# A change to a kernel

A Trainium2 kernel in Tile for eight cores. Each change is traced through the code before it is run; then its result is given, and at the end why.

## The inputs

From the reference program:

~~~python
D_MODEL = 1024
BATCH = 1
SEQ = 512
DEPTH = 1
HEAD_DIM = 64
N_FOX_HEADS = 8
N_DIL_HEADS = 8
FOX_WIDTH = N_FOX_HEADS * HEAD_DIM
DIL_WIDTH = N_DIL_HEADS * HEAD_DIM
MIX_WIDTH = FOX_WIDTH + DIL_WIDTH
IN_WIDTH = 3 * FOX_WIDTH + N_FOX_HEADS + 3 * DIL_WIDTH
DILATION_PATTERNS = ((128, 1), (512, 4), (2048, 16))
Q_BLOCK = 128
RMS_EPS = 1e-6
NEG_INF = -1e30
PEER_HEADS = 8
PEER_NKEYS = 128
PEER_EXPERTS = PEER_NKEYS * PEER_NKEYS
PEER_TOPK = 16
PEER_QDIM = 256
PEER_HALF = PEER_QDIM // 2
PEER_CHUNK = 128
kernel_name = "hybrid_fox_dilated_peer_block"
_drawn_inputs = setup_float32
def setup_float32(seed: int = 0) -> dict:
    key = jax.random.key(0)
    ks = jax.random.split(key, 14)
    f32 = jnp.float32
    sd = D_MODEL ** -0.5
    x = jax.random.normal(ks[0], (BATCH, SEQ, D_MODEL), f32)
    norm1_g = 1.0 + 0.05 * jax.random.normal(ks[1], (DEPTH, D_MODEL), f32)
    w_in = jnp.concatenate([
        sd * jax.random.normal(ks[2], (DEPTH, D_MODEL, 3 * FOX_WIDTH), f32),
        0.1 * sd * jax.random.normal(ks[3], (DEPTH, D_MODEL, N_FOX_HEADS), f32),
        sd * jax.random.normal(ks[4], (DEPTH, D_MODEL, 3 * DIL_WIDTH), f32),
    ], axis=-1)
    b_forget = 3.0 + 0.1 * jax.random.normal(ks[5], (DEPTH, N_FOX_HEADS), f32)
    w_out = MIX_WIDTH ** -0.5 * jax.random.normal(ks[6], (DEPTH, MIX_WIDTH, D_MODEL), f32)
    norm2_g = 1.0 + 0.05 * jax.random.normal(ks[7], (DEPTH, D_MODEL), f32)
    peer_wq = sd * jax.random.normal(ks[8], (DEPTH, D_MODEL, PEER_HEADS * PEER_QDIM), f32)
    peer_subkeys = PEER_HALF ** -0.5 * jax.random.normal(ks[9], (DEPTH, PEER_HEADS, 2, PEER_NKEYS, PEER_HALF), f32)
    peer_u = sd * jax.random.normal(ks[10], (DEPTH, PEER_EXPERTS, D_MODEL), f32)
    peer_v = (PEER_HEADS ** -0.5) * jax.random.normal(ks[11], (DEPTH, PEER_EXPERTS, D_MODEL), f32)
    normf_g = 1.0 + 0.05 * jax.random.normal(ks[12], (D_MODEL,), f32)
    return {"x": x, "norm1_g": norm1_g, "w_in": w_in, "b_forget": b_forget, "w_out": w_out,
            "norm2_g": norm2_g, "peer_wq": peer_wq, "peer_subkeys": peer_subkeys,
            "peer_u": peer_u, "peer_v": peer_v, "normf_g": normf_g}
def setup_float32(seed=0):
    import zlib
    import numpy as np
    out = dict(_drawn_inputs(seed))
    spreads = {}
    factors = {'b_forget': 23.76}
    for name, (base, spread) in spreads.items():
        noise = np.random.default_rng([zlib.crc32(name.encode()), seed]).standard_normal(out[name].shape)
        drawn = base * np.exp(spread * noise) if base else spread * noise
        out[name] = __import__('jax').numpy.asarray(drawn.astype(out[name].dtype))
    for name, factor in factors.items():
        out[name] = (out[name] * factor).astype(out[name].dtype)
    return out
def setup_inputs():
    return {k: jnp.asarray(v).astype(jnp.bfloat16) for k, v in setup_float32(0).items()}
~~~

## The kernel

This version passes the check below. Parts that the changes do not touch are left out, as marked.

~~~python
import contextlib
import numpy as np
import ml_dtypes
from concourse import bass, mybir
F32 = mybir.dt.float32
BF = mybir.dt.bfloat16
U32 = mybir.dt.uint32
ALU = mybir.AluOpType
ACTF = mybir.ActivationFunctionType
AX = mybir.AxisListType
GROUPS = [list(range(8))]
ALL = ("core_a", "core_b", "hbm")
EPS = 1e-6
BIG = 1e30
def input_shard_spec():
    return {
        "b_forget": (None, ALL),
        "peer_wq": (None, None, ALL),
        "peer_subkeys": (None, ALL, None, None, None),
        "peer_u": (None, ALL, None),
        "peer_v": (None, ALL, None),
    }
def _dil_tables():
    dist = 384 + np.arange(128)[:, None] - np.arange(512)[None, :]
    mult = ((dist <= 128).astype(np.int32) + (dist % 4 == 0) + (dist % 16 == 0)) * (dist >= 0)
    out = np.empty((8, 128, 512), np.float32)
    for h in range(8):
        bias = np.log(np.maximum(mult, 1)) - 2.0 ** (-(h + 1)) * dist
        out[h] = -np.where(mult > 0, bias, -BIG)
    return out.reshape(8 * 128, 512)
def kernel(tc, ins, outs):
# ... lines 32 to 36 left out
    iot8 = np.tile(np.repeat(np.arange(128), 8), (128, 1))
# ... lines 38 to 41 left out
    cf = np.tile(np.arange(128), (128, 2)).astype(np.uint32).view(np.float32)
# ... lines 43 to 52 left out
    with tc.sbuf_pool(name="const", bufs=1) as cp, tc.sbuf_pool(name="big", bufs=1) as bp, \
            tc.sbuf_pool(name="work", bufs=2) as wp, tc.sbuf_pool(name="ov", bufs=1) as ov, \
            tc.psum_pool(name="pst", bufs=2) as pst, tc.psum_pool(name="psa", bufs=3) as psa, tc.psum_pool(name="psu", bufs=1) as psu, \
            tc.psum_pool(name="psb", bufs=2) as psb:
        nc.scalar.preload_act_table_set("natural_log_exp_and_others")
        xs = [ov.tile([128, 2, 1024], BF, name=f"x_sb{h}", offset=32768 + 4096 * h) for h in range(2)]
        cbf_sb = cp.tile([128, 512], BF, name="cbf_sb")
        def load_x(t):
            nc.sync.dma_start(out=xs[t // 2][:, t % 2, :], in_=x[128 * t:128 * (t + 1), :])
# ... lines 62 to 66 left out
        grows = cp.tile([8, 128], BF, name="grows")
        nc.gpsimd.dma_start(out=grows[0:8, :], in_=ins["norm1_g"][0].rearrange("(o p) -> o p", p=128))
        g2row = cp.tile([1, 1024], BF, name="g2row")
        nc.gpsimd.dma_start(out=g2row[:], in_=ins["norm2_g"][0:1, :])
        g2p = cp.tile([1, 1024], BF, name="g2p")
# ... lines 72 to 74 left out
        bfor_b = cp.tile([128, 1], BF, name="bfor_b")
        nc.gpsimd.dma_start(out=bfor_b[:], in_=ins["b_forget"][0:1, :].broadcast_to([128, 1]))
        bfor = cp.tile([128, 1], F32, name="bfor")
        nc.gpsimd.tensor_copy(bfor[:], bfor_b[:])
        sel32 = cp.tile([128, 128], F32, name="sel32")
        w_sb = ov.tile([128, 8, 385], BF, name="w_sb", offset=57344)
        def load_w(i, c0, n):
            nc.sync.dma_start(out=w_sb[:, :, i:i + n],
                              in_=w_in[:, bass.ds(sp * n + c0, n)].rearrange("(o p) c -> p o c", p=128))
# ... lines 84 to 88 left out
        dil_sb = cp.tile([128, 512], F32, name="dil_sb")
# ... lines 90 to 92 left out
        wo_sb = ov.tile([128, 8, 1024], BF, name="wo_sb", offset=98304)
# ... lines 94 to 98 left out
        xos = [bp.tile([32, 1024], BF, name=f"xo_sb{h}") for h in range(2)]
# ... lines 100 to 102 left out
        u_sb = [ov.tile([128, 16, 256], BF, name=f"u_sb{b}", offset=8192 * b) for b in range(4)]
        wq_sb = bp.tile([128, 8, 256], BF, name="wq_sb")
        sk_sb = bp.tile([128, 2, 128], BF, name="sk_sb")
        cf_sb = cp.tile([128, 256], F32, name="cf_sb")
        iotau_sb = cf_sb[:].bitcast(U32).rearrange("p (a b) -> p a b", a=2)
        gfb = cp.tile([16, 1024], BF, name="gfb")
        iota_sb = cp.tile([128, 128, 8], BF, name="iota_sb")
        def load_u(lo, hi, hold=None):
            for b in range(lo, hi):
                if hold is not None:
                    nc.gpsimd.tensor_copy(u_sb[b // 2][0:1, 8 * (b % 2), 0:1], hold)
                for g in range(4):
                    nc.sync.dma_start(out=u_sb[b // 2][32 * g:32 * g + 32, 8 * (b % 2):8 * (b % 2) + 8, :],
                                      in_=u_loc[256 * b:256 * (b + 1), 256 * g:256 * g + 256].rearrange(
                                          "(e j) w -> j e w", j=32))
        epsc = cp.tile([128, 1], F32, name="epsc")
        nc.vector.memset(epsc[:], EPS)
        warm = cp.tile([128, 512], BF, name="warm")
        nc.vector.memset(warm[:], 0.0)
        def warm_up(n, after=None):
            wps = psa.tile([128, 512], F32, name="wps", tag="psa")
            for _ in range(n):
                with (tc.issue_after(after.ins) if after is not None else contextlib.nullcontext()):
                    last = nc.tensor.matmul(wps[:], lhsT=warm[:, 0:128], rhs=warm[:], start=True, stop=True)
            return last
        warm_up(9)
        def pin(after):
            return tc.issue_after(after.ins) if after is not None else contextlib.nullcontext()
        def rms_rstd(dst, ssq, n):
            nc.scalar.activation(dst, ssq, ACTF.Ln, bias=epsc[0:n, :], scale=1.0 / 1024)
            nc.scalar.activation(dst, dst, ACTF.Exp, scale=-0.5)
        def norm1(h):
            xn = ov.tile([128, 2, 1024], BF, name=f"xn{h}", offset=40960 + 4096 * h)
            tps = [(psb if h and d else psa).tile([128, 4, 2, 128], BF, name="tp", tag="psb" if h and d else "psa")
                   for d in range(2)]
            for tl in range(2):
                xt = xs[h][:, tl, :]
                junk = ov.tile([128, 1024], BF, name="junk", offset=65536 + 2048 * (2 * h + tl))
                ss = cp.tile([128, 2], F32, name=f"ss{h}{tl}")
                rstd = cp.tile([128, 1], F32, name=f"rstd{h}{tl}")
                nc.scalar.activation(junk[:, 0:512], xt[:, 0:512], ACTF.Square, accum_out=ss[:, 0:1])
                nc.vector.tensor_tensor_reduce(out=junk[:, 512:1024], in0=xt[:, 512:1024], in1=xt[:, 512:1024],
                                               scale=1.0, scalar=0.0, op0=ALU.mult, op1=ALU.add,
                                               accum_out=ss[:, 1:2])
                nc.vector.tensor_tensor(out=ss[:, 0:1], in0=ss[:, 0:1], in1=ss[:, 1:2], op=ALU.add)
# ... lines 148 to 151 left out
            return tps
        def evac_g(dst, ps, d, act):
            if act:
                return nc.scalar.activation(dst, ps, ACTF.Copy, scale=gT[:, d:d + 1])
            else:
                return nc.vector.tensor_scalar(out=dst, in0=ps, scalar1=gT[:, d:d + 1], scalar2=None, op0=ALU.mult)
        xnTs = [ov.tile([128, 8, 256], BF, name=f"xnT{h}", offset=49152 + 4096 * h) for h in range(2)]
        def evac1(h, tps):
            for d in range(8):
                evac_g(xnTs[h][:, d, :], tps[d // 4][:, d % 4].rearrange("p t c -> p (t c)"), d, d // 4)
        qTs = [bp.tile([128, 256], BF, name=f"qT{h}") for h in range(2)]
        kTs = [bp.tile([128, 256], BF, name=f"kT{h}") for h in range(2)]
        def proj_qk(h, i, dst, after=None):
            pool, tag = (pst, "pst") if (h, i) == (0, 0) else (psb, "psb")
            ps = pool.tile([128, 256], F32, name="ps_qk", tag=tag)
            with pin(after):
                for d in range(8):
                    nc.tensor.matmul(ps[:], lhsT=w_sb[:, d, 128 * i:128 * i + 128], rhs=xnTs[h][:, d, :],
                                     start=(d == 0), stop=(d == 7))
            if h == 1:
                nc.scalar.activation(dst[:], ps[:], ACTF.Copy, scale=-0.125 if i == 0 else 1.0)
            elif i == 0:
                nc.vector.tensor_scalar(out=dst[:], in0=ps[:], scalar1=-0.125, scalar2=None, op0=ALU.mult)
            else:
                nc.vector.tensor_copy(dst[:], ps[:])
        cb = cp.tile([128, 512], F32, name="cb")
        def forget(h, after=None):
            z_ps = (psa if h else psu).tile([128, 256], F32, name="z_ps", tag="psa" if h else "psu")
# ... lines 180 to 182 left out
            az = wp.tile([128, 256], F32, name="az", bufs=1)
            zm = wp.tile([128, 256], F32, name="zm", bufs=1)
            nc.scalar.activation(az[:], z_ps[:], ACTF.Abs, bias=bfor[:])
            with pin(after):
                nc.vector.tensor_scalar(out=zm[:], in0=z_ps[:], scalar1=bfor[:], scalar2=0.0, op0=ALU.add, op1=ALU.min)
            nc.scalar.activation(az[:], az[:], ACTF.Exp, scale=-1.0)
            lnz = nc.scalar.activation(az[:], az[:], ACTF.Ln, bias=1.0)
            with pin(after):
                nc.vector.tensor_tensor_scan(out=cb[:, 256 * h:256 * h + 256], data0=zm[:], data1=az[:],
                                           initial=cb[:, 255:256] if h else 0.0, op0=ALU.add,
                                           op1=ALU.subtract)
            return lastz, lnz
        vaug = bp.tile([128, 4, 2, 65], BF, name="vaug")
        nc.gpsimd.memset(vaug[:, :, :, 64:65], 1.0)
        def proj_v(ts, pool, tag, copy, after=None):
            n = len(ts)
            v_ps = pool.tile([128, n, 128], F32, name="v_ps", tag=tag)
            with pin(after):
                for k, t in enumerate(ts):
                    for d in range(8):
                        last = nc.tensor.matmul(v_ps[:, k, :], lhsT=xnTs[t // 2][:, d, 128 * (t % 2):128 * (t % 2) + 128],
                                                rhs=w_sb[:, d, 256:384], start=(d == 0), stop=(d == 7))
            copy(vaug[:, ts[0]:ts[0] + n, :, 0:64], v_ps[:].rearrange("p t (a b) -> p t a b", a=2))
            return last
        def scores(qb, hd, after=None):
            W = 128 * (qb + 1)
            pr = slice(64 * hd, 64 * hd + 64)
            s_ps = psa.tile([128, 512], F32, name="s_ps", tag="psa")
            lq = qTs[qb // 2][pr, 128 * (qb % 2):128 * (qb % 2) + 128]
            with pin(after):
                if qb > 1:
                    nc.tensor.matmul(s_ps[:, 0:256], lhsT=lq, rhs=kTs[0][pr, :], start=True, stop=True)
                k0 = 256 * (qb // 2)
                last = nc.tensor.matmul(s_ps[:, k0:W], lhsT=lq, rhs=kTs[qb // 2][pr, 0:W - k0], start=True,
                                        stop=(hd == 1))
                if hd == 0:
                    last = nc.tensor.matmul(s_ps[:, W - 128:W], lhsT=ident, rhs=mask_sb, start=False, stop=True)
            return s_ps, last
        os_ = [bp.tile([128, 2, 128], BF, name=f"o_sb{h}") for h in range(2)]
        lastexp = [None]
        lastred = [None]
        def att_p(qb, hd, s_ps, after=None, afterv=None):
            W = 128 * (qb + 1)
            s_sb = wp.tile([128, 512], F32, name="s_sb", bufs=3)
            nm = wp.tile([128, 1], F32, name="nm", bufs=4)
            bias = cb[:, 0:W] if hd == 0 else dil_sb[:, 512 - W:512]
            with pin(afterv):
                lastred[0] = nc.vector.tensor_tensor_reduce(out=s_sb[:, 0:W], in0=s_ps[:, 0:W], in1=bias, scale=1.0, scalar=3e38,
                                               op0=ALU.add, op1=ALU.min, accum_out=nm[:])
            p_sb = wp.tile([128, 512], BF, name="p_sb", bufs=4)
            with pin(after):
                lastexp[0] = nc.scalar.activation(p_sb[:, 0:W], s_sb[:, 0:W], ACTF.Exp, bias=nm[:], scale=-1.0)
            return p_sb
        def att_t(qb, p_sb, after=None, afterc=None):
            W = 128 * (qb + 1)
            pt_ps = pst.tile([128, 512], BF, name="pt_ps", tag="pst")
            with pin(after):
                for kb in range(qb + 1):
                    last = nc.tensor.transpose(pt_ps[:, 128 * kb:128 * kb + 128], p_sb[:, 128 * kb:128 * kb + 128],
                                               ident)
            pT = wp.tile([128, 512], BF, name="pT", bufs=3)
            with pin(afterc):
                nc.vector.tensor_copy(pT[:, 0:W], pt_ps[:, 0:W])
            return pT, last
        def att_o(qb, hd, pT, o_ps, after=None):
            with pin(after):
                for kb in range(qb + 1):
                    last = nc.tensor.matmul(o_ps[:, qb % 2, hd, :], lhsT=pT[:, 128 * kb:128 * kb + 128],
                                            rhs=vaug[:, kb, hd, :], start=(kb == 0), stop=(kb == qb))
            return last
        def att_z(h, o_ps, after=None):
            rz = wp.tile([128, 2, 2, 1], F32, name="rz", bufs=2)
            with pin(after):
                nc.vector.reciprocal(rz[:], o_ps[:, :, :, 64:65])
            return nc.vector.tensor_tensor(out=os_[h][:].rearrange("p t (a b) -> p t a b", a=2), in0=o_ps[:, :, :, 0:64],
                                    in1=rz[:].broadcast_to([128, 2, 2, 64]), op=ALU.mult)
        mxs = [ov.tile([16, 8, 2, 128], BF, name=f"mx{h}", offset=40960 + 4096 * h) for h in range(2)]
        xgs = [ov.tile([128, 2, 1024], BF, name=f"xg{h}", offset=49152 + 4096 * h) for h in range(2)]
        hs = [bp.tile([128, 256], F32, name=f"h_sb{h}") for h in range(2)]
        xn2s = [bp.tile([32, 1024], BF, name=f"xn2{h}") for h in range(2)]
        def e1(h):
            mx = mxs[h]
            with tc.collective(replica_groups=GROUPS, shared_outs=[mx[:]], sems=1, stream=f"e1{h}") as cc:
                inc = cc.remote_dma_broadcast_einops(mx[:], os_[h][:], remote_sem=cc.sems[0],
                                                     rearrange="R (S p) t h -> S p R t h")
                cc.wait_inc(cc.sems[0], inc, acquire=[mx[:]])
        lastmt = [None]
        def mix_t(h, after=None):
            mt_ps = pst.tile([128, 8, 2, 16], BF, name="mt_ps", tag="pst")
            with pin(after):
                for r in range(8):
                    for t in range(2):
                        last = nc.tensor.transpose(mt_ps[:, r, t, :], mxs[h][:, r, t, :], ident[0:16, 0:16])
            mT = bp.tile([128, 8, 32], BF, name=f"mT{h}")
            lastmt[0] = (nc.scalar.copy if h else nc.vector.tensor_copy)(mT[:], mt_ps[:].rearrange("p r t q -> p r (t q)"))
            return mT, last
        def out_proj(h, mT, after=None):
            hp = [psb.tile([128, 256], F32, name="h_ps", tag="psb") for n in range(2)]
            with pin(after):
                for c in range(4):
                    nc.tensor.matmul(hp[c // 2][32 * c:32 * c + 32, :], lhsT=ident[0:32, 0:32],
                                     rhs=xos[h][:, 256 * c:256 * c + 256], start=True, stop=False)
                for r in range(8):
                    for c in range(4):
                        lastp = nc.tensor.matmul(hp[c // 2][32 * c:32 * c + 32, :], lhsT=mT[:, r, :],
                                                 rhs=wo_sb[:, r, 256 * c:256 * c + 256], start=False, stop=(r == 7))
            return hp, lastp
        def norm2(h, hp, lastp, later=None, afterv=None):
            junk2 = wp.tile([128, 256], BF, name="junk2", bufs=1)
            sq = cp.tile([128, 1], F32, name=f"sq{h}")
            for n in range(2):
                pr = slice(64 * n, 64 * n + 64)
                nc.scalar.activation(junk2[pr, :], hp[n][pr, :], ACTF.Square, accum_out=sq[pr, :])
            sq_ps = pst.tile([128, 1], F32, name="sq_ps", tag="pst")
            if later:
                lastp = later(lastp)
            with tc.issue_after(lastp.ins):
                lastp = nc.tensor.matmul(sq_ps[:], lhsT=sel32[:], rhs=sq[:], start=True, stop=True)
            rstd2 = cp.tile([128, 1], F32, name=f"rstd2{h}")
            rms_rstd(rstd2[:], sq_ps[:], 128)
            for c in range(4):
                pr = slice(32 * c, 32 * c + 32)
                dst = xn2s[h][:].rearrange("p (c b g j) -> p g c b j", c=4, b=2, g=4)[:, c]
                src = hp[c // 2][pr, :].rearrange("p (c j b) -> p c b j", c=4, b=2)
                if c > 1:
                    aft1 = nc.scalar.activation(dst, src, ACTF.Copy, scale=rstd2[pr, :])
                else:
                    with pin(afterv):
                        aft0 = nc.vector.tensor_scalar(out=dst, in0=src, scalar1=rstd2[pr, :],
                                                       scalar2=None, op0=ALU.mult)
            return lastp, aft0, aft1
        lasth = [None]
        def keep_h(h, hp, aft):
            with tc.issue_after(aft.ins):
                nc.scalar.copy(hs[h][0:64, :], hp[0][0:64, :])
                lasth[0] = nc.scalar.copy(hs[h][64:128, :], hp[1][64:128, :])
        def e2(h):
            xg = xgs[h]
            with tc.collective(replica_groups=GROUPS, shared_outs=[xg[:]], sems=1, stream=f"e2{h}") as cc:
                inc = cc.remote_dma_broadcast_einops(xg[:], xn2s[h][:], remote_sem=cc.sems[0],
                                                     repeat="R (t p) d -> S (R p) t d", sizes={"t": 2})
                cc.wait_inc(cc.sems[0], inc, acquire=[xg[:]])
        xTs = [bp.tile([128, 8, 256], BF, name=f"xT{h}") for h in range(2)]
        lastev = [None, None]
        def tok_t(h, after=None):
            with pin(after):
                for dd in range(4):
                    pool, tag = (psb, "psb") if (dd > 1) != (h == 1) else (psa, "psa")
                    tp = pool.tile([128, 2, 2, 128], BF, name="tp", tag=tag)
                    for e in range(2):
                        d = 2 * dd + e
                        for t in range(2):
                            last = nc.tensor.transpose(tp[:, e, t, :], xgs[h][:, t, 128 * d:128 * d + 128], ident)
                    for e in range(2):
                        d = 2 * dd + e
                        lastev[dd % 2] = evac_g(xTs[h][:, d, :], tp[:, e].rearrange("p t c -> p (t c)"), d + 8, dd % 2)
            return last
        uT = ov.tile([128, 16, 4, 128, 2], BF, name="uT", offset=65536)
        def u_block(i, after=None):
            with pin(after):
                src = u_sb[i // 4][:, 4 * (i % 4):4 * (i % 4) + 4, :].rearrange("p e w -> p (e w)").bitcast(U32)
                dst = uT[:, i].rearrange("p c e b -> p (c e b)").bitcast(U32)
                last = nc.vector.transpose(out=dst.rearrange("p (c e k) -> p e c k", c=4, e=4),
                                    in_=src.rearrange("p (e c k) -> p e c k", e=4, c=4))
            return last
        tps = norm1(0)
        tps1 = norm1(1)
        gps = pst.tile([128, 8], BF, name="gps", tag="pst")
        nc.tensor.transpose(gps[:], grows[:], ident[0:8, 0:8])
        gT = cp.tile([128, 16], F32, name="gT")
        nc.vector.tensor_copy(gT[:, 0:8], gps[:])
        evac1(0, tps)
        evac1(1, tps1)
# ... lines 356 to 358 left out
        lastz, lnz = forget(0)
        sa = [scores(*ua[k], lastz)[0] for k in range(2)]
        proj_v([0, 1], psb, "psb", nc.scalar.copy)
        o_a = psu.tile([128, 2, 2, 65], F32, name="o_ps", tag="psu")
        pts = []
        for hd in (1, 0):
            pt_ps = pst.tile([128, 3, 128], BF, name="pt_ps", tag="pst")
            pts.append(pt_ps)
            for k in range(2):
                s_ps = sa[k] if hd else scores(1 - k, 0)[0]
                p_sb = att_p(1 - k, hd, s_ps, lnz)
                for kb in range(2 - k):
                    lastpt = nc.tensor.transpose(pt_ps[:, 2 * k + kb, :], p_sb[:, 128 * kb:128 * kb + 128], ident)
        for hd in (1, 0):
            pT = wp.tile([128, 512], BF, name="pT", bufs=3)
# ... lines 374 to 379 left out
        proj_qk(1, 0, qTs[1])
        sA, last = scores(3, 1)
        sB, last = scores(2, 1, last)
        e1(0)
        load_u(0, 1, os_[0][0:1, 0, 0:1])
        nc.gpsimd.tensor_copy(wq_sb[0:1, 0, 0:1], os_[0][0:1, 0, 0:1])
        for g in range(4):
            nc.sync.dma_start(out=wq_sb[32 * g:32 * g + 32].rearrange("j (c b) k -> j c (b k)", b=2),
                              in_=wq_loc[256 * g:256 * g + 256, :].rearrange("(c j b) k -> j c (b k)", c=4, b=2))
        load_u(1, 2, os_[0][0:1, 0, 0:1])
        o_b = psu.tile([128, 2, 2, 65], F32, name="o_ps", tag="psu")
        pA = att_p(3, 1, sA)
        mT, last = mix_t(0, last)
        pB = att_p(2, 1, sB, None, lastmt[0])
        last = proj_v([2], psa, "psa", nc.scalar.copy, last)
        hp, last = out_proj(0, mT, last)
        last = proj_v([3], psa, "psa", nc.scalar.copy, last)
        sC, last = scores(3, 0, last)
        ha = norm2(0, hp, last)
        gps2 = pst.tile([128, 8], F32, name="gps2", tag="pst")
        last = ha[0]
        for d in range(8):
            with pin(last):
                last = nc.tensor.matmul(gps2[:, d:d + 1], lhsT=g2p[:, 128 * d:128 * d + 128], rhs=ident[0:1, 0:1],
                                        start=True, stop=True)
        nc.scalar.copy(gT[:, 8:16], gps2[:])
        sD, last = scores(2, 0, last)
        pC = att_p(3, 0, sC, ha[2])
        pD = att_p(2, 0, sD)
        keep_h(0, hp, lastexp[0])
        tA, last = att_t(3, pA, last)
        tB, last = att_t(2, pB, last)
        last = warm_up(2, last)
        tC, last = att_t(3, pC, last)
        last = att_o(3, 1, tA, o_b, last)
        last = att_o(2, 1, tB, o_b, last)
        tD, last = att_t(2, pD, last)
        last = att_o(3, 0, tC, o_b, last)
        last = lasta = att_o(2, 0, tD, o_b, last)
        e2(0)
        nc.gpsimd.tensor_copy(sk_sb[0:1, 0, 0:1], xn2s[0][0:1, 1023:1024])
        nc.sync.dma_start(out=sk_sb[:], in_=sk_loc.rearrange("h k d -> k h d"))
        nc.gpsimd.tensor_copy(cf_sb[0:1, 0:1], xn2s[0][0:1, 1023:1024])
        nc.sync.dma_start(out=cf_sb[:], in_=c_f[:, :])
        load_u(2, 3, xn2s[0][0:1, 1023:1024])
        v_sb = [ov.tile([128, 4, 1024], BF, name=f"v_sb{b}", offset=8192 * b) for b in range(4)]
        def load_v(b):
            nc.gpsimd.tensor_copy(v_sb[b][0:1, 0, 0:1], xTs[1][0:1, 0, 0:1] if b < 2 else rts[1][0:1, 1, 47:48])
            nc.sync.dma_start(out=v_sb[b][:], in_=v_loc[512 * b:512 * (b + 1), :].rearrange("(i p) d -> p i d", p=128))
        rects = [(0, 1, 16), (1, 1, 8), (2, 2, 5), (4, 4, 3), (8, 8, 1)]
        NC_ = sum(n * b for _, n, b in rects)
        rrs = []
        rts = []
        def route_q(half, q2, p, after=None, ds=range(8), ps=None):
            pool, tag = (pst, "pst") if p else (psu, "psu") if half else (psa, "psa")
            if ps is None:
                ps = pool.tile([128, 256], F32, name="ps_q2", tag=tag)
            with pin(after):
                for d in ds:
                    last = nc.tensor.matmul(ps[:], lhsT=wq_sb[:, d, 128 * p:128 * p + 128], rhs=xTs[half][:, d, :],
                                            start=(d == 0), stop=(d == 7))
            if 7 not in ds:
                return last, ps
            nc.scalar.copy(q2[:, p, :], ps[:])
            return last
        def route_s(half, q2, after):
            s_ps = pst.tile([128, 2, 2, 128], F32, name="sc_ps", tag="pst")
            with pin(after):
                for t in range(2):
                    for p in range(2):
                        last = nc.tensor.matmul(s_ps[:, t, p, :], lhsT=q2[:, p, 128 * t:128 * t + 128],
                                                rhs=skT[:, p, :], start=True, stop=True)
            return s_ps, last
        def route(half, s_ps, after=None, aftere=None, afterx=None, fill=None):
            vals = bp.tile([128, 2, 2, 16], F32, name="vals", bufs=2)
            for t in range(2):
                pk = wp.tile([128, 2, 128], F32, name="pk")
                with pin(after):
                    nc.vector.scalar_tensor_tensor(out=pk[:].bitcast(U32), in0=s_ps[:, t].bitcast(U32),
                                                   scalar=0xFFFFFF80, in1=iotau_sb, op0=ALU.bitwise_and,
                                                   op1=ALU.bitwise_or)
                for p in range(2):
                    with pin(afterx if t and p else None):
                        nc.vector.max(out=vals[:, t, p, 0:8], in_=pk[:, p, :])
                    pk2 = wp.tile([128, 128], F32, name="pk2")
                    nc.vector.match_replace(out=pk2[:], in_to_replace=vals[:, t, p, 0:8], in_values=pk[:, p, :],
                                            imm_value=-3e38)
                    lastm = nc.vector.max(out=vals[:, t, p, 8:16], in_=pk2[:])
            idx = bp.tile([128, 2, 2, 16], U32, name="idx", bufs=2)
            if fill:
                with pin(lastm):
                    after = u_block(fill[0])
                after = u_block(fill[0] + 1, after)
            with pin(after):
              nc.vector.tensor_scalar(out=idx[:], in0=vals[:].bitcast(U32), scalar1=127, scalar2=None,
                                    op0=ALU.bitwise_and)
            nc.vector.tensor_scalar(out=idx[:, :, 0, :], in0=idx[:, :, 0, :], scalar1=7, scalar2=None,
                                    op0=ALU.logical_shift_left)
            dv = bp.tile([128, 2, 2, 16], F32, name="dv", bufs=2)
            nc.vector.tensor_tensor(out=dv[:], in0=vals[:], in1=vals[:, :, :, 0:1].broadcast_to([128, 2, 2, 16]),
                                    op=ALU.subtract)
            nc.vector.tensor_scalar(out=dv[:, :, 0, :], in0=dv[:, :, 0, :], scalar1=-0.015625, scalar2=None,
                                    op0=ALU.add)
            cd = bp.tile([128, 2, NC_], F32, name="cd", bufs=2)
            ci = bp.tile([128, 2, NC_], U32, name="ci", bufs=2)
            o = 0
            for a0, n, b in rects:
                src_a = dv[:, :, 0, a0:a0 + n].unsqueeze(3).broadcast_to([128, 2, n, b])
                src_b = dv[:, :, 1, 0:b].unsqueeze(2).broadcast_to([128, 2, n, b])
                ia = idx[:, :, 0, a0:a0 + n].unsqueeze(3).broadcast_to([128, 2, n, b])
                ib = idx[:, :, 1, 0:b].unsqueeze(2).broadcast_to([128, 2, n, b])
                dsti = slice(o, o + n * b)
                nc.vector.tensor_tensor(out=cd[:, :, dsti].rearrange("p t (a b) -> p t a b", a=n), in0=src_a,
                                        in1=src_b, op=ALU.add)
                nc.vector.tensor_tensor(out=ci[:, :, dsti].rearrange("p t (a b) -> p t a b", a=n), in0=ia,
                                        in1=ib, op=ALU.bitwise_or)
                o += n * b
            lastc = nc.vector.scalar_tensor_tensor(out=cd[:].bitcast(U32), in0=cd[:].bitcast(U32), scalar=0xFFFFC000,
                                           in1=ci[:], op0=ALU.bitwise_and, op1=ALU.bitwise_or)
            top = bp.tile([128, 2, 16], F32, name="top", bufs=2)
            after = None
            if fill:
                after = u_block(fill[1] + 1, u_block(fill[1], lastc))
            for t in range(2):
                with pin(after):
                    nc.vector.max(out=top[:, t, 0:8], in_=cd[:, t, :])
                cd2 = wp.tile([128, NC_], F32, name="cd2")
                nc.vector.match_replace(out=cd2[:], in_to_replace=top[:, t, 0:8], in_values=cd[:, t, :],
                                        imm_value=-3e38)
                lastt = nc.vector.max(out=top[:, t, 8:16], in_=cd2[:])
            ge = bp.tile([128, 2, 16], F32, name="ge", bufs=2)
            gz = bp.tile([128, 2], F32, name="gz", bufs=2)
            with pin(aftere):
                lastg = nc.scalar.activation(ge[:], top[:], ACTF.Exp)
            ids = bp.tile([128, 2, 2, 16], U32, name="ids", bufs=2)
            nc.vector.tensor_scalar(out=ids[:, 0], in0=top[:].bitcast(U32), scalar1=7, scalar2=127,
                                    op0=ALU.logical_shift_right, op1=ALU.bitwise_and)
            nc.vector.tensor_scalar(out=ids[:, 1], in0=top[:].bitcast(U32), scalar1=127, scalar2=None,
                                    op0=ALU.bitwise_and)
            rt = bp.tile([128, 2, 48], BF, name="rt", bufs=2)
            nc.vector.tensor_copy(rt[:, :, 0:32].rearrange("p t (j k) -> p j t k", j=2), ids[:])
            rts.append(rt)
            if half == 0:
                route_z(0, ge, gz, rt)
            else:
                later.append(lambda: route_z(1, ge, gz, rt))
            return lastg, lastt
        later = []
        def route_z(half, ge, gz, rt):
            nc.vector.tensor_reduce(out=gz[:], in_=ge[:], axis=AX.X, op=ALU.add)
            nc.vector.reciprocal(gz[:], gz[:])
            nc.vector.tensor_tensor(out=rt[:, :, 32:48], in0=ge[:], in1=gz[:].unsqueeze(2).broadcast_to([128, 2, 16]),
                                    op=ALU.mult)
            rr = bp.tile([16, 8, 2, 48], BF, name="rr", bufs=2)
            with tc.collective(replica_groups=GROUPS, shared_outs=[rr[:]], sems=1, stream=f"e3{half}") as cc:
                inc = cc.remote_dma_broadcast_einops(rr[:], rt[:], remote_sem=cc.sems[0],
                                                     rearrange="R (S q) t f -> S q R t f")
                cc.wait_inc(cc.sems[0], inc, acquire=[rr[:]])
            rrs.append(rr)
        aTs = [ov.tile([128, 16, 256], BF, name=f"aT{h}", offset=32768 + 8192 * h) for h in range(2)]
        def hid_mm(h, i, after=None):
            pool, tag = (psb, "psb") if (h, i) == (0, 6) else (psa, "psa")
            ps = pool.tile([128, 2, 256], F32, name="hid_ps", tag=tag)
            with pin(after):
                for e in range(2):
                    for d in range(8):
                        last = nc.tensor.matmul(ps[:, e, :], lhsT=uT[:, i + e, d // 2, :, d % 2], rhs=xTs[h][:, d, :],
                                                start=(d == 0), stop=(d == 7))
            return ps, last
        def hid_g(h, i, ps, after=None):
            with pin(after):
                return nc.scalar.activation(aTs[h][:, i:i + 2, :], ps[:], ACTF.Gelu)
        def hid(h, i, after=None, afterg=None):
            ps, last = hid_mm(h, i, after)
            return last, hid_g(h, i, ps, afterg)
        grs = []
        ros = []
        def gates_ro(half, after):
            rr = rrs[half]
            ro_ps = pst.tile([128, 3, 2, 16], BF, name="ro_ps", tag="pst")
            rc = bp.tile([16, 2, 3, 8, 16], BF, name="rc", bufs=2)
# ... lines 561 to 567 left out
            ro = bp.tile([128, 3, 32], BF, name="ro", bufs=2)
            nc.scalar.copy(ro[:], ro_ps[:].rearrange("p j t q -> p j (t q)"))
            ros.append(ro)
            return last
        gTs = []
        def gates_oh(half, q, after=None):
            ro = ros[half]
            oh = wp.tile([128, 2, 128, 8], BF, name="oh", bufs=3)
            def bc(j):
                return ro[:, j, 8 * q:8 * q + 8].unsqueeze(1).broadcast_to([128, 128, 8])
            with pin(after):
                nc.vector.tensor_tensor(out=oh[:, 0], in0=iota_sb[:], in1=bc(0), op=ALU.is_equal)
                nc.vector.tensor_tensor(out=oh[:, 1], in0=iota_sb[:], in1=bc(1), op=ALU.is_equal)
            return oh, nc.vector.tensor_tensor(out=oh[:, 1], in0=oh[:, 1], in1=bc(2), op=ALU.mult)
        def gates_mm(half, q, oh, after=None):
            if q == 0:
                gTs.append(ov.tile([128, 8, 16, 32], BF, name=f"gT_sb{half}", offset=49152 + 8192 * half))
            for g in range(2):
                g_ps = psb.tile([128, 4, 128], F32, name="g_ps", tag="psb")
# ... lines 587 to 591 left out
                t0 = 8 * q + 4 * g
                nc.scalar.copy(gTs[half][:, :, :, t0:t0 + 4].rearrange("p s i t -> p t (s i)"), g_ps[:])
            return after
        def e4(half):
            if half == 0:
                grs.extend(ov.tile([128, 8, 16, 32], BF, name=f"gr{h}", offset=98304 + 8192 * h) for h in range(2))
            gr = grs[half]
            with tc.collective(replica_groups=GROUPS, shared_outs=[gr[:]], sems=1, stream=f"e4{half}") as cc:
                inc = cc.remote_dma_broadcast_einops(gr[:], gTs[half][:], remote_sem=cc.sems[0],
                                                     rearrange="R p S i t -> S p R i t")
                cc.wait_inc(cc.sems[0], inc, acquire=[gr[:]])
            return gr
        def weigh(half, gr, after):
            with pin(after):
                for i in range(16):
                    a = aTs[half][:, i, :].rearrange("p (t s q) -> p t s q", t=2, s=8)
                    last = nc.vector.tensor_tensor(out=a, in0=a, in1=gr[:, :, i, :].rearrange("p s (t q) -> p t s q", t=2),
                                                   op=ALU.mult)
            return last
        zb = att_z(1, o_b)
        e1(1)
        load_u(3, 6, os_[1][0:1, 0, 0:1])
        last = tok_t(0, lasta)
        ul = lastev[0]
        for i in range(2):
            ul = u_block(i, ul)
        skT = bp.tile([128, 2, 128], BF, name="skT")
        skp = pst.tile([128, 2, 128], BF, name="skp", tag="pst")
        for p in range(2):
            with pin(last):
                last = nc.tensor.transpose(skp[:, p, :], sk_sb[:, p, :], ident)
        with pin(ul):
            ul = nc.vector.tensor_copy(skT[:], skp[:])
        for i in range(2, 6):
            ul = u_block(i, ul)
        q2a = bp.tile([128, 2, 256], BF, name="q2", bufs=2)
        last = route_q(0, q2a, 0, last)
        mT, last = mix_t(1, last)
        last, q2p = route_q(0, q2a, 1, last, range(4))
        hp, last = out_proj(1, mT, last)
        h0 = []
        def fill0(after):
            after = route_q(0, q2a, 1, after, range(4, 8), q2p)
            return after
        hb = norm2(1, hp, last, fill0, ul)
        keep_h(1, hp, hb[2])
        e2(1)
        nc.gpsimd.tensor_copy(iota_sb[0:1, 0, 0:1], xn2s[1][0:1, 1023:1024])
        nc.sync.dma_start(out=iota_sb[:], in_=c_iota[:, :].rearrange("p (c t) -> p c t", t=8))
        nc.sync.dma_start(out=gfb[:], in_=ins["normf_g"][:].unsqueeze(0).broadcast_to([16, 1024]))
        load_u(6, 8, xn2s[1][0:1, 1023:1024])
        h0, last = hid_mm(0, 0, hb[0])
        sc, last = route_s(0, q2a, last)
        h1, last = hid_mm(0, 2, last)
        last = tok_t(1, last)
        gl = hid_g(0, 0, h0, lasth[0])
        gl = hid_g(0, 2, h1, gl)
        q2b = bp.tile([128, 2, 256], BF, name="q2", bufs=2)
        last = route_q(1, q2b, 0, last)
        last = route_q(1, q2b, 1, last)
        last, gl = hid(0, 4, last, gl)
        gea, rtt = route(0, sc, ul, gl, lastev[0], (6, 8))
        sc, last = route_s(1, q2b, last)
        ul = rtt
        for i in range(10, 16):
            ul = u_block(i, ul)
        for k in range(3, 8):
            last, gl = hid(0, 2 * k, last, gea)
            if k == 7:
                last = gates_ro(0, last)
        last, gl = hid(1, 0, last, gl)
        gea, rtt = route(1, sc, ul, gl)
        oh0, vl = gates_oh(0, 0, rtt)
        oh1, vl = gates_oh(0, 1, vl)
        later[0]()
        for b in range(4):
            load_v(b)
        last = hid(1, 2, last, gea)[0]
        last = gates_mm(0, 0, oh0, last)
        oh0, vl = gates_oh(0, 2, vl)
        last = hid(1, 4, last, gea)[0]
        last = gates_mm(0, 1, oh1, last)
        oh1, vl = gates_oh(0, 3, vl)
        last = hid(1, 6, last, gea)[0]
        last = gates_mm(0, 2, oh0, last)
        last = gates_ro(1, last)
        oh0, vl = gates_oh(1, 0, vl)
        last = hid(1, 8, last, gea)[0]
        last = gates_mm(0, 3, oh1, last)
        gr0 = e4(0)
        oh1, vl = gates_oh(1, 1, vl)
        last = hid(1, 10, last, gea)[0]
        last = gates_mm(1, 0, oh0, last)
        last = hid(1, 12, last, gea)[0]
        last = gates_mm(1, 1, oh1, last)
        last, lastg = hid(1, 14, last, gea)
        oh0, vl = gates_oh(1, 2, vl)
        last = gates_mm(1, 2, oh0, last)
        vl = weigh(0, gr0, vl)
        h16s = []
        def load_h16(h):
            h16s.append(ov.tile([16, 2, 1024], F32, name=f"h16{h}", offset=49152 + 8192 * h))
            for t in range(2):
                for c in range(4):
                    p0 = 32 * c + 16 * t
                    nc.sync.dma_start(out=h16s[h][:, t, 256 * c:256 * c + 256], in_=hs[h][p0:p0 + 16, :])
# ... lines 698 to 701 left out
        pes = [ov.tile([128, 1024], BF, name=f"pe_sb{t}", offset=65536 + 8192 * t) for t in range(4)]
        rss = [ov.tile([128, 1024], BF, name=f"rs{t}", offset=67584 + 8192 * t) for t in range(4)]
        hfs, hgs = [], []
        ssfs = [cp.tile([16, 3], F32, name=f"ssf{t}") for t in range(4)]
        def expert_out(t, n, after=None):
            cs = slice(cuts[t][n], cuts[t][n + 1])
            w = cs.stop - cs.start
            ps = psa.tile([128, 512], F32, name="pe_ps", tag="psa")
            with pin(after):
                for i in range(16):
                    last = nc.tensor.matmul(ps[:, 0:w], lhsT=aTs[t // 2][:, i, 128 * (t % 2):128 * (t % 2) + 128],
                                            rhs=v_sb[i // 4][:, i % 4, cs], start=(i == 0), stop=(i == 15))
            nc.scalar.copy(pes[t][:, cs], ps[:, 0:w])
            with tc.collective(replica_groups=GROUPS, shared_outs=[rss[t][:, cs]], sems=1, stream=f"e5{t}{n}") as cc:
                inc = cc.remote_dma_broadcast_einops(rss[t][:, cs], pes[t][:, cs], remote_sem=cc.sems[0],
# ... lines 717 to 719 left out
        def residual(t, n, after):
            cs = slice(cuts[t][n], cuts[t][n + 1])
            w = cs.stop - cs.start
            pool, tag = (pst, "pst") if n == 1 else (psu, "psu")
            rd = pool.tile([128, 512], F32, name="rd_ps", tag=tag)
            with pin(after):
                last = nc.tensor.matmul(rd[0:16, 0:w], lhsT=sel32[0:16, 0:16], rhs=h16s[t // 2][:, t % 2, cs], start=True, stop=False)
            return rd, last
        bsums = [cp.tile([16, 1], F32, name=f"bsum{t}") for t in range(4)]
        def mean_in(t):
            if len(cuts[t]) == 4:
                nc.vector.tensor_tensor(out=ssfs[t][:, 0:1], in0=ssfs[t][:, 0:1], in1=ssfs[t][:, 1:2], op=ALU.add)
            return nc.vector.tensor_scalar(out=bsums[t][:], in0=ssfs[t][:, 0:1], scalar1=1.0 / 1024, scalar2=EPS,
                                           op0=ALU.mult, op1=ALU.add)
        def reduce_in(t, n, after, rd=None):
            cs = slice(cuts[t][n], cuts[t][n + 1])
            w = cs.stop - cs.start
            jf = wp.tile([16, 512], BF, name="jf")
            if rd is not None:
                with pin(after):
                    last = nc.tensor.matmul(rd[0:16, 0:w], lhsT=sel_sb[:, 0:16], rhs=rss[t][:, cs], start=False,
                                            stop=True)
                nc.scalar.activation(jf[:, 0:w], rd[0:16, 0:w], ACTF.Square, accum_out=ssfs[t][:, n:n + 1])
                if n == 1:
                    after = mean_in(t)
                with (pin(after) if n == 1 else contextlib.nullcontext()):
                    nc.vector.tensor_tensor(out=hgs[t][:, cs], in0=rd[0:16, 0:w], in1=gfb[:, cs], op=ALU.mult)
                return last
            rd = psb.tile([128, 512], F32, name="rd_ps", tag="psb")
# ... lines 749 to 753 left out
            for c in range(4):
                cc_ = slice(cs.start + q * c, cs.start + q * c + q)
                nc.vector.tensor_tensor(out=hfs[t][:, cc_], in0=rd[32 * c:32 * c + 16, 0:q], in1=h16s[t // 2][:, t % 2, cc_],
                                        op=ALU.add)
            nc.scalar.activation(jf[:, 0:w], hfs[t][:, cs], ACTF.Square, accum_out=ssfs[t][:, n:n + 1])
            nc.vector.tensor_tensor(out=hgs[t][:, cs], in0=hfs[t][:, cs], in1=gfb[:, cs], op=ALU.mult)
            return last
        def finish_tile(t):
            rf = wp.tile([16, 1], F32, name="rf")
# ... lines 763 to 765 left out
            bsum = bsums[t]
            nc.scalar.activation(rf[:], ssfs[t][:, n:n + 1], ACTF.Ln, bias=bsum[:], scale=1.0 / 1024)
            nc.scalar.activation(rf[:], rf[:], ACTF.Exp, scale=-0.5)
            of = ov.tile([16, 1024], BF, name="of", offset=69632 + 8192 * t)
            cut = 1024 if t == 2 else 640
            nc.vector.tensor_scalar(out=of[:, 0:cut], in0=hgs[t][:, 0:cut], scalar1=rf[:], scalar2=None, op0=ALU.mult)
            if cut < 1024:
                nc.scalar.activation(of[:, cut:1024], hgs[t][:, cut:1024], ACTF.Copy, scale=rf[:])
            og = ov.tile([128, 1024], BF, name="og", offset=71680 + 8192 * t)
            with tc.collective(replica_groups=GROUPS, shared_outs=[og[:]], sems=1, stream=f"e6{t}") as cc:
# ... lines 776 to 779 left out
        for t in range(4):
            last = expert_out(t, 0, last)
            if t == 0:
# ... lines 783 to 787 left out
                for k in range(4):
                    hfs.append(ov.tile([16, 1024], F32, name=f"hf{k}", offset=98304 + 8192 * (k % 2)))
                    hgs.append(ov.tile([16, 1024], F32, name=f"hg{k}", offset=102400 + 8192 * (k % 2)))
# ... lines 791 to 796 left out
        last = reduce_in(3, 0, last)
        last = expert_out(3, 2, last)
        rd2, last = residual(3, 2, last)
        rd1, last = residual(3, 1, last)
        last = reduce_in(3, 1, last, rd1)
# ... lines 802 to 804 left out
~~~

## The check

Each version is built for the chip and then run in the instruction-level simulator with its race detector on. The run must end, and the outputs must be finite and agree with the reference within bounds. A version can fail by a data race, a semaphore race, a deadlock, NaN or inf, wrong values, a read of memory that it has not written, or a refusal by the build. The simulator fills memory that was never written with NaN and refuses most reads of bytes that still belong to an earlier tile. Tile gives a tile its slot at its first write; tiles of one tag take their slots in the order in which the code first writes them, while other ready work may be reordered; a deadlock over slots is found when the kernel is built.

## Change 1, to the kernel above

~~~diff
--- before.py
+++ after.py
@@ -229,10 +229,12 @@
             with pin(afterv):
                 lastred[0] = nc.vector.tensor_tensor_reduce(out=s_sb[:, 0:W], in0=s_ps[:, 0:W], in1=bias, scale=1.0, scalar=3e38,
                                                op0=ALU.add, op1=ALU.min, accum_out=nm[:])
-            p_sb = wp.tile([128, 512], BF, name="p_sb", bufs=4)
-            with pin(after):
-                lastexp[0] = nc.scalar.activation(p_sb[:, 0:W], s_sb[:, 0:W], ACTF.Exp, bias=nm[:], scale=-1.0)
-            return p_sb
+            def finish(after):
+                p_sb = wp.tile([128, 512], BF, name="p_sb", bufs=4)
+                with pin(after):
+                    lastexp[0] = nc.scalar.activation(p_sb[:, 0:W], s_sb[:, 0:W], ACTF.Exp, bias=nm[:], scale=-1.0)
+                return p_sb
+            return (lambda: finish(after())) if callable(after) else finish(after)
         def att_t(qb, p_sb, after=None, afterc=None):
             W = 128 * (qb + 1)
             pt_ps = pst.tile([128, 512], BF, name="pt_ps", tag="pst")
@@ -393,22 +395,23 @@
         pB = att_p(2, 1, sB, None, lastmt[0])
         last = proj_v([2], psa, "psa", nc.scalar.copy, last)
         hp, last = out_proj(0, mT, last)
-        last = proj_v([3], psa, "psa", nc.scalar.copy, last)
         sC, last = scores(3, 0, last)
+        pC = att_p(3, 0, sC, lambda: ha[2])
+        tA, last = att_t(3, pA, last)
         ha = norm2(0, hp, last)
+        pC = pC()
+        last = proj_v([3], psa, "psa", nc.scalar.copy, ha[0])
+        sD, last = scores(2, 0, last)
+        pD = att_p(2, 0, sD, None, ha[1])
+        keep_h(0, hp, lastexp[0])
+        tB, last = att_t(2, pB, last)
         gps2 = pst.tile([128, 8], F32, name="gps2", tag="pst")
-        last = ha[0]
         for d in range(8):
             with pin(last):
                 last = nc.tensor.matmul(gps2[:, d:d + 1], lhsT=g2p[:, 128 * d:128 * d + 128], rhs=ident[0:1, 0:1],
                                         start=True, stop=True)
-        nc.scalar.copy(gT[:, 8:16], gps2[:])
-        sD, last = scores(2, 0, last)
-        pC = att_p(3, 0, sC, ha[2])
-        pD = att_p(2, 0, sD)
-        keep_h(0, hp, lastexp[0])
-        tA, last = att_t(3, pA, last)
-        tB, last = att_t(2, pB, last)
+        with pin(lastexp[0]):
+            nc.scalar.copy(gT[:, 8:16], gps2[:])
         last = warm_up(2, last)
         tC, last = att_t(3, pC, last)
         last = att_o(3, 1, tA, o_b, last)
@@ -467,9 +470,10 @@
                     lastm = nc.vector.max(out=vals[:, t, p, 8:16], in_=pk2[:])
             idx = bp.tile([128, 2, 2, 16], U32, name="idx", bufs=2)
             if fill:
-                with pin(lastm):
-                    after = u_block(fill[0])
-                after = u_block(fill[0] + 1, after)
+                after = lastm
+                for i in fill[0]:
+                    after = u_block(i, after)
+                aftere = aftere()
             with pin(after):
               nc.vector.tensor_scalar(out=idx[:], in0=vals[:].bitcast(U32), scalar1=127, scalar2=None,
                                     op0=ALU.bitwise_and)
@@ -499,7 +503,9 @@
             top = bp.tile([128, 2, 16], F32, name="top", bufs=2)
             after = None
             if fill:
-                after = u_block(fill[1] + 1, u_block(fill[1], lastc))
+                after = lastc
+                for i in fill[1]:
+                    after = u_block(i, after)
             for t in range(2):
                 with pin(after):
                     nc.vector.max(out=top[:, t, 0:8], in_=cd[:, t, :])
@@ -537,11 +543,12 @@
                 cc.wait_inc(cc.sems[0], inc, acquire=[rr[:]])
             rrs.append(rr)
         aTs = [ov.tile([128, 16, 256], BF, name=f"aT{h}", offset=32768 + 8192 * h) for h in range(2)]
-        def hid_mm(h, i, after=None):
+        def hid_mm(h, i, after=None, es=(0, 1), ps=None):
             pool, tag = (psb, "psb") if (h, i) == (0, 6) else (psa, "psa")
-            ps = pool.tile([128, 2, 256], F32, name="hid_ps", tag=tag)
-            with pin(after):
-                for e in range(2):
+            if ps is None:
+                ps = pool.tile([128, 2, 256], F32, name="hid_ps", tag=tag)
+            with pin(after):
+                for e in es:
                     for d in range(8):
                         last = nc.tensor.matmul(ps[:, e, :], lhsT=uT[:, i + e, d // 2, :, d % 2], rhs=xTs[h][:, d, :],
                                                 start=(d == 0), stop=(d == 7))
@@ -612,26 +619,25 @@
         e1(1)
         load_u(3, 6, os_[1][0:1, 0, 0:1])
         last = tok_t(0, lasta)
-        ul = lastev[0]
-        for i in range(2):
-            ul = u_block(i, ul)
         skT = bp.tile([128, 2, 128], BF, name="skT")
         skp = pst.tile([128, 2, 128], BF, name="skp", tag="pst")
         for p in range(2):
             with pin(last):
                 last = nc.tensor.transpose(skp[:, p, :], sk_sb[:, p, :], ident)
-        with pin(ul):
+        with pin(lastev[0]):
             ul = nc.vector.tensor_copy(skT[:], skp[:])
-        for i in range(2, 6):
+        for i in range(4):
             ul = u_block(i, ul)
         q2a = bp.tile([128, 2, 256], BF, name="q2", bufs=2)
         last = route_q(0, q2a, 0, last)
+        last = route_q(0, q2a, 1, last)
         mT, last = mix_t(1, last)
-        last, q2p = route_q(0, q2a, 1, last, range(4))
+        sc, last = route_s(0, q2a, last)
         hp, last = out_proj(1, mT, last)
         h0 = []
         def fill0(after):
-            after = route_q(0, q2a, 1, after, range(4, 8), q2p)
+            ps, after = hid_mm(0, 0, after, (0,))
+            h0.append(ps)
             return after
         hb = norm2(1, hp, last, fill0, ul)
         keep_h(1, hp, hb[2])
@@ -640,8 +646,7 @@
         nc.sync.dma_start(out=iota_sb[:], in_=c_iota[:, :].rearrange("p (c t) -> p c t", t=8))
         nc.sync.dma_start(out=gfb[:], in_=ins["normf_g"][:].unsqueeze(0).broadcast_to([16, 1024]))
         load_u(6, 8, xn2s[1][0:1, 1023:1024])
-        h0, last = hid_mm(0, 0, hb[0])
-        sc, last = route_s(0, q2a, last)
+        h0, last = hid_mm(0, 0, hb[0], (1,), h0[0])
         h1, last = hid_mm(0, 2, last)
         last = tok_t(1, last)
         gl = hid_g(0, 0, h0, lasth[0])
@@ -649,9 +654,12 @@
         q2b = bp.tile([128, 2, 256], BF, name="q2", bufs=2)
         last = route_q(1, q2b, 0, last)
         last = route_q(1, q2b, 1, last)
-        last, gl = hid(0, 4, last, gl)
-        gea, rtt = route(0, sc, ul, gl, lastev[0], (6, 8))
-        sc, last = route_s(1, q2b, last)
+        pe = []
+        def hid4():
+            pe.extend(hid(0, 4, last, gl))
+            return pe[1]
+        gea, rtt = route(0, sc, ul, hid4, lastev[0], (range(4, 8), (8, 9)))
+        sc, last = route_s(1, q2b, pe[0])
         ul = rtt
         for i in range(10, 16):
             ul = u_block(i, ul)
~~~

### Trace

1. The diff in order.
 - `att_p`: the Exp and its `p_sb` tile move into `finish(after)`; a callable `after` returns a lambda. Tag `p_sb`, bufs 4.
 - First-half schedule: `scores(3, 0)`, `att_t(3, pA)`, `norm2`, `proj_v([3])`, `scores(2, 0)`, `att_t(2, pB)`, `gps2` and `keep_h` are reordered; tags psa and pst, tile `gT[:, 8:16]`.
 - `route`: `fill` becomes two iterables; `aftere` is called when `fill` is set.
 - `hid_mm`: new `es` and `ps`, so one psa bank can be filled in two calls.
 - Second half: u blocks 0–3 follow the skT copy, `route_q(0, q2a, 1)` is whole again, `route_s(0)` moves before `out_proj(1)`, `fill0` runs half of `hid_mm(0, 0)`.
 - `hid(0, 4)` is now traced inside `route` by `hid4`.

2. `att_p`. Could the lambda meet an undefined `ha`? `pC = att_p(3, 0, sC, lambda: ha[2])` only stores it; `pC = pC()` comes after `ha = norm2(0, hp, last)`, and the name lives in the same function. `ha[2]` is `aft1`, an ACT instruction, and the Exp is on ACT. Other callers pass None or an instruction such as `lnz`; nothing printed makes an instruction callable. The p_sb order stays four from the first loop, then pA, pB, pC, pD, one round of four slots each. Closed by the line `pC = pC()`, which precedes `att_p(2, 0, sD, None, ha[1])`.

3. s_sb has 3 slots: pA, pB, pC, then pD waits for the Exp of pA, which depends on nothing later. nm has 4. Both close.

4. psa (3 slots) in the first half: sA, sB, v2, sC, v3, sD, wps. sC takes a slot when pA's reduce has read sA. v3 takes a slot freed by v2's ACT copy or by pB's reduce of sB, pinned after `lastmt[0]`, the DVE copy of mT, which `out_proj` needs anyway. sD and wps take whichever is free next; v2's ACT copy and pC's reduce of sC have no pin. Does a PE wait close a loop? The PE order is out_proj, sC, tA, sq, v3, sD, tB, gps2, warm, tC. pD's reduce waits for `ha[1]` on DVE, which waits for rstd2 and so for the sq matmul, which is ahead of sD. Every wait points backwards in this order.

5. pst (2 slots): mt, pt of tA, sq, pt of tB, gps2, pt of tC, pt of tD. sq takes mt's slot after the mT copy. tB takes a slot freed by the DVE copy of tA or by the Ln that reads sq. gps2 takes the other. tC needs a slot from tB's copy or from the gT copy; the gT copy is pinned after `lastexp[0]`, the Exp of pD, fed by sD, which PE issued before gps2. No cycle. pT has 3 slots: tD waits for tA's reader `att_o(3, 1, ...)`, which is before `att_t(2, pD)` in order, or an even earlier one. Closes.

6. Data of this half. vaug block 3 must exist before `att_o(3, 1, ...)`: `proj_v([3])` is still traced earlier, and it reads xnT1 (bytes 53248–57344), which xg1 reuses only in `e2(1)`. `gT[:, 8:16]` is first read by `tok_t(0)` with `d + 8`, traced after the ACT copy. `keep_h` still follows the Exp of pD and the last norm2 reads of hp; hp's two psb slots are next wanted by `tok_t(0)`, traced later. Closed.

7. u blocks. Does every block 0..15 still run once and before its reader? First loop `range(4)`: 0,1,2,3. `fill[0] = range(4, 8)`: 4–7. `fill[1] = (8, 9)` is a tuple that is iterated, so 8 and 9, not a half-open range. Then 10–15. Sixteen in all. Block 0 reads u_sb[0] slots 0–3 and block 3 slots 12–15, filled by `load_u(0, 1)` and `load_u(1, 2)`; blocks 4–7 read u_sb[1], from `load_u(2, 3)` and the first trip of `load_u(3, 6)`. All are traced before.

8. Readers: `hid_mm(0, 0)` uses 0,1; `hid_mm(0, 2)` uses 2,3. `hid(0, 4)` uses 4,5: had it been traced at its old place, it would read uT before the writes. In the new code `aftere = aftere()` stands after the loop over `fill[0]`, so the dependency is recorded. k=3 uses 6,7, k=4 uses 8,9, both traced after `route(0)`. Closed.

9. `hid4` takes `last` and `gl` at call time: the last matmul of `route_q(1, q2b, 1)` and the second gelu, as neither is rebound until `route` returns. `pe[0]` then pins `route_s(1)`. `route(1)` has no fill, so its plain `gl` is never called; the following `hid(0, 6)` uses `gea`. The route Exp is pinned after `pe[1]`, the gelu. Loop? That gelu needs blocks 4,5, which follow `lastm`; `lastm` follows `lastev[0]` of `tok_t(1)`, earlier on PE than hid4. Nothing there waits for the Exp. Closed.

10. Split `hid_mm(0, 0)`. `fill0` writes `ps[:, 0, :]`, eight matmuls with start and stop complete; the sq matmul goes to another bank; then `(1,)` writes `ps[:, 1, :]` with `start=True` in the same 2 KiB bank. The Trainium skill's PSUM page says that `first_mm` clears the written bits of the bank and not its data, and group 0 has no matmul left to add. Is the right tile passed? `h0, last = hid_mm(0, 0, hb[0], (1,), h0[0])` evaluates `h0[0]`, the appended tile, before rebinding. The only reader, `hid_g(0, 0, h0, ...)`, follows both halves and covers both. No reader touches the bank between.

11. Is uT block 0 available at that place without a loop? PE waits for u_block 0, after the skT copy, after skp, which PE did earlier. The DVE part of norm2(1) waits for `ul`, block 3, which needs no PE result after skp. Closed.

12. pst, second half: skp, q2 p1, mt1, sc, sq1, q2b p1, sc1, ro. mt1 takes skp's slot after the skT copy; sc needs q2 p1 copied, and it reads q2a anyway; sq1 takes mt1's slot after the ACT copy; sc is held until route's two pk reads, pinned only after `ul`. q2b p1 takes a slot freed by those pk reads or by the Ln that reads sq1. sc1 takes whichever is free; both frees precede it. psa: tok dd0, dd1, q2 p0, h0, h1, tok(1) dd2, dd3, hid4: the former sequence. The slot of h0 is freed by a gelu pinned after keep_h(1), which waits for sq1, before tok_t(1) on PE. No cycle.

13. Overlays: v_sb[1] covers u_sb[1], whose reads in blocks 4–7 are now later, but `load_v` is traced after `route(1)`, so its first write waits for their release. uT at 65536–98304 keeps its range, and its first block is now merely later. Part of forget, gates_ro and others is left out; none is needed by these steps.

14. No fault remains. The riskiest new access is the read of uT blocks 4 and 5 by `hid(0, 4)`, closed by `aftere = aftere()` standing after the `fill[0]` loop; next is the shared bank of h0, closed by step 10. The remaining doubt is a slot or scheduling cycle in the reordered pins. The forecast is a pass.

Verdict before the run: it passes the check (chance of passing: 88 in 100).

### Result

The version passed the check.

## Why change 1 passed

A near version read memory that it had not written, or went out of bounds:

~~~text
concourse.bass_interp.WorkerFailure: Worker process crashed during simulation: 1 (exit code 1), 2 (exit code 1), 3 (exit code 1), 5 (exit code 1), 6 (exit code 1)
Worker 1 raised RuntimeError: Attempt to read data for sbuf tensor uT_207 (id: 51) accessed memory that's uninitialized
(The other workers' errors are in this exception's `raised`, and on stderr.)
~~~

From that version to this one:

~~~diff
--- before.py
+++ after.py
@@ -474,4 +474,5 @@
                 for i in fill[0]:
                     after = u_block(i, after)
+                aftere = aftere()
             with pin(after):
               nc.vector.tensor_scalar(out=idx[:], in0=vals[:].bitcast(U32), scalar1=127, scalar2=None,
@@ -654,7 +655,10 @@
         last = route_q(1, q2b, 0, last)
         last = route_q(1, q2b, 1, last)
-        last, gl = hid(0, 4, last, gl)
-        gea, rtt = route(0, sc, ul, gl, lastev[0], (range(4, 8), (8, 9)))
-        sc, last = route_s(1, q2b, last)
+        pe = []
+        def hid4():
+            pe.extend(hid(0, 4, last, gl))
+            return pe[1]
+        gea, rtt = route(0, sc, ul, hid4, lastev[0], (range(4, 8), (8, 9)))
+        sc, last = route_s(1, q2b, pe[0])
         ul = rtt
         for i in range(10, 16):
~~~

The place most easily broken is the read of `uT` blocks 4 and 5 by `hid(0, 4)`. Change 1 leaves only `range(4)` of the blocks traced before `route(0)` and moves 4 and 5 into it, where 6 and 7 already were, so that `fill[0]` is now 4 to 7. Tile takes a read's dependency from the writes traced before it, so a `hid(0, 4)` traced at its old place, ahead of `route`, has no writer to wait for.

The near version did that: it kept `last, gl = hid(0, 4, last, gl)` in front of `gea, rtt = route(0, sc, ul, gl, lastev[0], (range(4, 8), (8, 9)))`. Its message, a read of `uT_207` that is "uninitialized", fits matmuls reading `uT[:, 4 + e, ...]` before `u_block(4)` and `u_block(5)` had run; the message names only the tensor, but in that version 4 and 5 are the only blocks read by a call traced ahead of their writes.

Here the call is wrapped in `hid4`, and `aftere = aftere()` stands after `after = u_block(i, after)` has run for 4, 5, 6 and 7, so the matmuls are traced behind their writers. `pe[0]` then carries the last matmul to `route_s(1, q2b, pe[0])`. Blocks 6 to 9 are read only by `hid` calls traced after `route(0)`.

On a chip. No chip run of this version is shown, and a pass in the simulator leaves that open.

The trace in hindsight. The forecast was right. Step 8 decided it: it named the old place of `hid(0, 4)` as the read before write and closed it with `aftere = aftere()`; the near version's run bears that out. Step 7's count of blocks, 4 + 4 + 2 + 6 = 16, holds.

Step 12's list "skp, q2 p1, mt1, sc, sq1, q2b p1, sc1, ro" agrees with the printed order of the pst tiles. The result settles step 14's doubt about a slot or scheduling cycle. No step rested on left-out lines.

To carry over. When a change moves writes of a shared tile later in the Tile program, check for each block that every read is traced after its write; a deferred call must be invoked behind the loop that writes what it reads.
